# Transformer block with gated recurrence, windowed attention, feed-forward and final normalisation

A Trainium2 kernel in raw Bass, and a series of changes to it. Each change is traced through the code, then its result is given.

The kernel walks the sequence in superblocks of `T = 512` tokens, the last one peeled off by `over_superblocks`, and each engine runs its own program in one block. The sync engine loads weights and inputs, the scalar and vector engines split each weight unit into a high and a low part, and the tensor engine adds three products per block into the PSUM banks `M`, while `X` holds transposes, attention scores and the recurrence's products. In the recurrence each head has `NCH = 8` chunks: `update` forms the chunk products, the vector engine folds them one by one into `st`, and `output` multiplies those states with the queries. The GPSIMD engine builds the masks and constants, prepares the keys and carries state from one superblock to the next. All order between engines comes from explicit semaphore counts, whose targets are mostly computed from `it`, the head, the step or the slot.

## The inputs

The reference program's inputs, by name, type and shape:

~~~text
x: float32 [1, 2048, 1024]
ln1_g: float32 [1, 1024]
w_in: float32 [1, 1024, 2816]
lb_logits: float32 [2, 512]
hgrn_norm_g: float32 [1, 512]
attn_sinks: float32 [1, 8]
attn_norm_g: float32 [1, 512]
w_out: float32 [1, 1024, 1024]
ln2_g: float32 [1, 1024]
w_gate: float32 [1, 1024, 2816]
w_up: float32 [1, 1024, 2816]
w_down: float32 [1, 2816, 1024]
final_g: float32 [1024]
~~~

## The kernel

This version passes the check below. Parts that the changes do not touch are left out, as marked.

~~~python
from contextlib import ExitStack
import concourse.bass as bass
from concourse import mybir
F32 = mybir.dt.float32
F32R = mybir.dt.float32r
I32 = mybir.dt.int32
ALU = mybir.AluOpType
ACT = mybir.ActivationFunctionType
AX_X = mybir.AxisListType.X
P = 128
T = 512
TB = T // P
CHUNK = 64
NCH = T // CHUNK
HEADS = 4
KV = 2
PAIRS = 4
BLOCK = 128
EPS = 1e-6
MASKED = -1e30
STEPS = PAIRS * TB
IN_GROUPS = 22
K_SLOT, V_SLOT = 0, 2
Q_SLOT = (1, 3, 8, 13)
F_SLOT = (4, 9, 14, 18)
SPLIT = 7
OUT_A = 22
A_UNITS = 4
A_KS = ((0, 1), (2, 4), (5, 6), (3, 7))
A_PLAN = {22: (0, 1), 23: (2,), 24: (4, 5), 25: (6,), 26: (7, 3)}
A_LAST = (1, 4, 6, 3)
XT_SLOT = 19
SLOTS = 27
SCORE, PROBS, P_TURN, PV = 2, 3, 4, 5
BV_TURN = 3
SWA_SUM, SWA_MUL = 21, 22
KEY_PRODUCTS, V_TURN, KEYS, UPDATE, OUTPUT, NORM_SUM, NORM_MUL = 2, 3, 3, 4, 5, 6, 7
PREP_PART = 3
FINAL_SUM, FINAL_TURN = 0, 2
def unit_made_at(slot):
    return {23: None, 24: 25, 25: 26, 26: None}.get(slot, slot + 2)
def column_of(slot):
    if slot == K_SLOT:
        return 2560
    if slot == V_SLOT:
        return 2688
    if slot in Q_SLOT:
        return 2048 + P * Q_SLOT.index(slot)
    a, part = head_part(slot)
    return (512, 0, 1024, 1536)[part] + P * a
def head_part(slot):
    for a, first in enumerate(F_SLOT):
        if 0 <= slot - first < 4:
            return a, slot - first
    return None, None
def head_at(slot, offset):
    return F_SLOT.index(slot - offset) if slot - offset in F_SLOT else None
def step_at(slot, first):
    return slot - first if 0 <= slot - first < STEPS else None
def is_first(n):
    return isinstance(n, int) and n == 0
def block_program(nc, x, ln1_g, w_in, lb_logits, hgrn_norm_g, attn_sinks, attn_norm_g, w_out, ln2_g,
                  w_gate, w_up, w_down, final_g, out):
    S, D = x.shape[1], x.shape[2]
    FF = w_gate.shape[2]
    NSB = S // T
    KD = D // P
    KF = FF // P
    CS = D // P
    assert S % T == 0 and KD == 8 and KF % 2 == 0 and TB == CS // 2
    DOWN_PARTS = [min(8, KF - k) for k in range(0, KF, 8)]
    ND = len(DOWN_PARTS)
    OUT_B = OUT_A + A_UNITS
    FFN0 = OUT_B + CS - 4
    DOWN0 = FFN0 + 2 * KF
    UNITS = DOWN0 + CS * ND
    assert DOWN_PARTS[1] == 8
    assert UNITS % 2 == 0 and DOWN0 % 2 == 0 and FFN0 % 2 == 0 and (2 * ND) % 2 == 0
    UH = UNITS // 2
    GROUPS = DOWN0
    DPARTS = CS * ND
# ... lines 82 to 89 left out
    with ExitStack() as ctx:
        def sb(name, shape, dt=F32):
            return ctx.enter_context(nc.sbuf_tensor(name, shape, dt))
        def sem(name):
            return ctx.enter_context(nc.semaphore(name))
        def sems(name, n):
            return [sem(f"{name}{i}") for i in range(n)]
        h = sb("h", [P, KD, T])
        uhi = sb("uhi", [P, KD, T], F32R)
        ulo = sb("ulo", [P, KD, T], F32R)
        raw = [sb(f"raw{i}", [P, 8, P]) for i in range(2)]
        whi = [sb(f"whi{i}", [P, 8, P], F32R) for i in range(2)]
        wlo = [sb(f"wlo{i}", [P, 8, P], F32R) for i in range(2)]
        xs = [sb(f"xs{i}", [P, D]) for i in range(2)]
        os_ = [sb(f"os{i}", [P, D]) for i in range(2)]
        keyz = sb("keyz", [P, KV, 2, T + BLOCK])
        vals = sb("vals", [P, TB + 1, KV * 64])
        kst = sb("kst", [P, TB, P])
        g1row = sb("g1row", [P, D])
        state = sb("state", [P, HEADS, P])
        gu = [sb(f"gu{i}", [P, T]) for i in range(2)]
        dist = sb("dist", [P, 2 * BLOCK])
        dist0 = sb("dist0", [P, 2 * BLOCK])
        ident = sb("ident", [P, P])
        ones = sb("ones", [P, P])
        causal = sb("causal", [P, P])
        g2 = sb("g2", [P, KD]); gf = sb("gf", [P, KD])
        ga = sb("ga", [P, HEADS]); gb = sb("gb", [P, PAIRS])
        lbl = sb("lbl", [P, 2, HEADS]); lbs = sb("lbs", [P, 4, HEADS])
        f_mul = sb("f_mul", [P, HEADS]); f_add = sb("f_add", [P, HEADS])
        sinks = sb("sinks", [P, 8]); nsinks = sb("nsinks", [P, 8])
        epst = sb("epst", [P, 1])
        xss = sb("xss", [P, 1]); xnrm = sb("xnrm", [P, 1]); xrn = sb("xrn", [P, 1])
# ... lines 123 to 129 left out
        ctx.enter_context(nc.sbuf_tensor("arena", [P, 2 * KF, T], F32))
# ... lines 131 to 134 left out
        if len(free_tiles) < 28:
            extra = ctx.enter_context(nc.sbuf_tensor("extra", [P, 28 - len(free_tiles), T], F32))
            base = nc.sbuf_base - 4 * T * (28 - len(free_tiles))
            free_tiles += [base + 4 * T * k for k in range(28 - len(free_tiles))]
        def tile(name, shape=(P, T)):
            return nc.alloc_sbuf_tensor_at(name, list(shape), F32, offset=free_tiles.pop(0))
        forget, key, cuminv, gateq, ivT, iv, sqo = (
            tile(n) for n in ("forget", "key", "cuminv", "gateq", "ivT", "iv", "sqo"))
        kstate = forget
        amask = tile("amask", (P, TB, P))
# ... lines 145 to 160 left out
        M = [ctx.enter_context(nc.psum_tensor(f"M{i}", [P, T], F32)) for i in range(4)]
        X = [ctx.enter_context(nc.psum_tensor(f"X{i}", [P, T], F32)) for i in range(4)]
        LAST_BANKS = (X[2:4], M[2:4], M[0:2], X[0:2])
        s_par = sem("s_par")
        s_idn = sem("s_idn")
        s_ini = sem("s_ini")
        s_ini2 = sem("s_ini2")
        s_ini3 = sem("s_ini3")
# ... lines 169 to 180 left out
        s_xr = sem("s_xr")
        s_xn = sem("s_xn")
        s_ptr0 = sem("s_ptr0")
        s_xh = sems("s_xh", 4)
        s_xtr = sem("s_xtr")
        s_xT = sem("s_xT")
        s_nsum = sem("s_nsum")
        s_root = sem("s_root")
        s_rroot = sem("s_rroot")
        s_xuhi = sem("s_xuhi")
        s_xulo = sem("s_xulo")
        s_uhi = sem("s_uhi")
        s_ulo = sem("s_ulo")
        s_kcar = sem("s_kcar")
        s_vcar = sem("s_vcar")
        s_k = sem("s_k")
        s_bvT = sem("s_bvT")
        s_vtr = sem("s_vtr")
        s_vals = sem("s_vals")
        s_q = sem("s_q")
        s_score = sem("s_score")
        s_bias = sem("s_bias")
        s_mx = sem("s_mx")
        s_nm = sem("s_nm")
        s_nms = sem("s_nms")
        s_exp = sem("s_exp")
        s_den = sem("s_den")
        s_rd = sem("s_rd")
        s_prob = sem("s_prob")
        s_ptr = sem("s_ptr")
        s_pT = sem("s_pT")
        s_pv = sem("s_pv")
# ... lines 213 to 238 left out
        s_ktr = sem("s_ktr")
        s_kz = sem("s_kz")
        s_a = sem("s_a")
        s_am = sem("s_am")
        s_upd = sem("s_upd")
        s_st = sem("s_st")
        s_scar = sem("s_scar")
        s_o = sem("s_o")
# ... lines 247 to 256 left out
        s_hsq = sem("s_hsq")
        s_hacc = sem("s_hacc")
        s_gate = sems("s_gate", 2)
        s_up = sems("s_up", 2)
        s_silu = sems("s_silu", 2)
        s_prod = sems("s_prod", 2)
        s_ahi = sems("s_ahi", 2)
        s_alo = sems("s_alo", 2)
        s_h2 = sems("s_h2", 2)
        s_h2sq = sems("s_h2sq", 2)
        s_h2acc = sems("s_h2acc", 2)
        s_fin = sems("s_fin", 2)
        s_ftr = sem("s_ftr")
        s_osa = sem("s_osa")
        s_osb = sem("s_osb")
        INI, DST = 9, 4
        block = ctx.enter_context(nc.Block())
        def wait_group_read(eng, it, slot):
            a, part = head_part(slot)
            if slot == K_SLOT:
                eng.wait_ge(s_k, it * 4 + 4)
            elif slot == V_SLOT:
                eng.wait_ge(s_bvT, it + 1)
            elif slot in Q_SLOT:
                eng.wait_ge(s_q, it * PAIRS + Q_SLOT.index(slot) + 1)
            else:
                eng.wait_ge((s_tf, s_qs, s_iv, s_gs)[part], it * HEADS + a + 1)
        def wait_unit_used(eng, it, n):
            eng.wait_ge(s_group, it * GROUPS + n - 1)
        def over_superblocks(eng, prologue, body):
            prologue()
            if NSB > 1:
                with eng.Fori(0, NSB - 1) as it:
                    body(it, False)
            body(NSB - 1, True)
        @block.sync
        def _(sp):
            sp.dma_start(g1row[:, :], ln1_g[0, :].partition_broadcast(P)).then_inc(s_g1, 16)
            def load(it, s, k, src, nb=8, dst=None):
                if not is_first(it * UH + k):
                    sp.wait_ge(s_lo[s], it * UH + k)
                sp.dma_start(raw[s][:, 0:nb, :] if dst is None else dst, src).then_inc(s_raw[s], 16)
            def load_x(it, b, dst, done):
                sp.dma_start(dst[:, :], x_t[bass.ds(it * TB + b, 1), :, :].rearrange("o p d -> (o p) d")
                             ).then_inc(done, 16)
            def load_half(it, half, b):
                if half:
                    sp.wait_ge(s_xtr, it * 2 * TB + b + 1)
                else:
                    sp.wait_ge(s_ptr0, it * 2 * TB + 2 * TB)
                sp.dma_start(xh[b], x_half[bass.ds(it * TB + b, 1), half:half + 1, :, :].rearrange("o h p d -> (o h p) d")
                             ).then_inc(s_xh[b], 16)
            def load_in(it, units):
                for n in units:
                    load(it, n % 2, n // 2, w_in_k[:, :, column_of(n):column_of(n) + P])
# ... lines 312 to 314 left out
            for dst, src in ((g2, ln2_g), (ga, hgrn_norm_g), (gb, attn_norm_g)):
                sp.dma_start(dst[:, :], src.rearrange("o (k p) -> p (o k)", p=P),
                             allow_slow_non_contiguous=True).then_inc(s_par, 16)
            sp.dma_start(gf[:, :], final_g.rearrange("(k p) -> p k", p=P),
                         allow_slow_non_contiguous=True).then_inc(s_par, 16)
            for l in range(2):
                sp.dma_start(lbl[:, l, :], lb_logits[l, :].rearrange("(k p) -> p k", p=P),
                             allow_slow_non_contiguous=True).then_inc(s_par, 16)
            sp.dma_start(sinks[:, :], attn_sinks[0, :].partition_broadcast(P)).then_inc(s_par, 16)
            def prologue():
                load_in(0, (1,))
                for b in range(2, TB):
                    load_x(0, b, first_x[b], s_x0[b])
                load_in(0, range(2, SPLIT + 2))
# ... lines 329 to 358 left out
        def _(pe):
            mm, tr = nc.tensor.matmul, nc.tensor.transpose
            def product(bank, s, hi, lo, kb, first, last):
                mm(bank, whi[s][:, kb, :], hi, start=first, stop=False)
                mm(bank, whi[s][:, kb, :], lo, start=False, stop=False)
                return mm(bank, wlo[s][:, kb, :], hi, start=False, stop=last)
            def spread(bank, factors, done):
                for b in range(TB):
                    last = mm(bank[:, b * P:(b + 1) * P], factors[:, b:b + 1].broadcast_to([P, P]), ident[:, :],
                              start=True, stop=True)
                last.then_inc(done, 1)
            def sums_spread(bank, squares, done):
                mm(bank[:, :], ones[:, :], squares, start=True, stop=True).then_inc(done, 1)
            def sums(bank, squares, done):
                for b in range(TB):
                    last = mm(bank[:, b:b + 1], squares[:, b * P:(b + 1) * P], ones[:, 0:1], start=True, stop=True)
                last.then_inc(done, 1)
            def prep(it, b, tile=xs[1]):
                pe.wait_ge(s_xn, it * TB + b + 2)
                for half in range(2):
                    if not is_first(it * 2 * TB + 2 * b):
                        pe.wait_ge(s_xulo, it * 2 * TB + 2 * b - 1 + half)
                    for c in range(4):
                        k = 4 * half + c
                        last = tr(X[2 + half][:, c * P:(c + 1) * P], tile[:, k * P:(k + 1) * P], ident[:, :])
                    last.then_inc(s_ptr0, 1)
# ... lines 385 to 396 left out
            def out_a(it, k, first, last_k):
# ... lines 398 to 402 left out
                else:
                    pe.wait_ge(s_yblo, it * PAIRS + k - HEADS + 1)
                pe.wait_ge(s_lo[unit % 2], it * UH + unit // 2 + 1)
                for c in (1, 2, 0, 3):
                    if first and c < 3:
                        wait_group_read(pe, it, {1: 19, 2: 20, 0: 21}[c])
                    if first and c == 3:
                        pe.wait_ge(s_oT, it * PAIRS + PAIRS)
                    last = product(M[c][:, :], unit % 2, yhi[:, k, :], ylo[:, k, :], 4 * kk + c, first, last_k)
                return last
            def v_values(it):
                pe.wait_ge(s_bvT, it + 1)
                if not is_first(it):
                    pe.wait_ge(s_rroot, it * 2)
                for b in range(TB):
                    last = tr(X[1][:, b * P:(b + 1) * P], ivT[:, b * P:(b + 1) * P], ident[:, :])
                last.then_inc(s_vtr, 1)
            def scores(it, i):
# ... lines 421 to 423 left out
                if b == 0:
                    pe.wait_ge(s_q, it * PAIRS + p + 1)
                if i:
                    pe.wait_ge(s_bias, it * STEPS + i)
# ... lines 428 to 440 left out
            def pv(it, i):
                p, b = divmod(i, TB)
                g = p // 2
                pe.wait_ge(s_pT, it * STEPS + i + 1)
                if b == 0 and p:
                    pe.wait_ge(s_oT, it * PAIRS + p)
                for par in range(2):
                    for kb in range(2):
                        last = mm(M[3][64 * par:64 * par + 64, b * P:(b + 1) * P],
                                  vals[:, b + kb, 64 * g:64 * g + 64],
                                  pT[i % 2][:, (2 * par + kb) * P:(2 * par + kb + 1) * P],
# ... lines 452 to 462 left out
            def keys(it, a):
                pe.wait_ge(s_key, it * HEADS + a + 1)
                pe.wait_ge(s_qdec, it * HEADS + a + 1)
                if a:
                    pe.wait_ge(s_y1, it * HEADS + a)
                else:
                    pe.wait_ge(s_osa, it * TB + 1)
                for b in range(TB):
                    last = mm(X[2][:, b * P:(b + 1) * P], key[:, b * P:(b + 1) * P],
                              qdec[a % 2][:, b * P:(b + 1) * P], start=True, stop=True)
                last.then_inc(s_a, 1)
            def key_turn(it, a):
                pe.wait_ge(s_kst, it * HEADS + a + 1)
                pe.wait_ge(s_ivt, it * HEADS + a + 1)
                for b in range(TB):
                    last = tr(X[3][:, b * P:(b + 1) * P], kstate[:, b * P:(b + 1) * P], ident[:, :])
                last.then_inc(s_ktr, 1)
            def update(it, a):
                pe.wait_ge(s_kz, it * HEADS + a + 1)
                pe.wait_ge(s_am, it * HEADS + a + 1)
                for b in range(TB):
                    for c in range(2):
                        rows = slice(CHUNK * c, CHUNK * c + CHUNK)
                        last = mm(X[2 + c][:, b * P:(b + 1) * P], kst[rows, b, :], iv[rows, b * P:(b + 1) * P],
                                  start=True, stop=True)
                last.then_inc(s_upd, 1)
            def output(it, a):
                pe.wait_ge(s_st, it * NCH * HEADS + NCH * a + NCH - 1)
                for b in range(TB):
                    mm(X[2][:, b * P:(b + 1) * P], iv[:, b * P:(b + 1) * P], amask[:, b, :],
                       start=(b == 0), stop=False, skip_group_check=True)
                for n in range(NCH):
                    before = state[:, a, :] if n == 0 else st[(n - 1) // 4][:, (n - 1) % 4, :]
                    last = mm(X[2][:, n * CHUNK:(n + 1) * CHUNK], before,
                              qdec[a % 2][:, n * CHUNK:(n + 1) * CHUNK],
                              start=False, stop=(n == NCH - 1), skip_group_check=True)
                last.then_inc(s_o, 1)
            def head_sum(it, a):
                pe.wait_ge(s_sq, it * HEADS + a + 1)
                pe.wait_ge(s_st, it * NCH * HEADS + NCH * a + NCH)
                sums(X[3], sqo, s_asum)
            def head_mul(it, a):
                pe.wait_ge(s_arr, it * HEADS + a + 1)
                spread(X[3], hrnrm, s_amul)
            def x_turn(it, j):
                half, b = divmod(j, TB)
                pe.wait_ge(s_xh[b], it * 32 + 16 * half + 16)
                if j:
# ... lines 511 to 516 left out
            def final_sum(it):
                for half in range(2):
                    pe.wait_ge(s_h2acc[half], it * (KD // 2) + KD // 2 + 1)
                sums(X[1], sacc, s_nsum)
            def final_turn(it, b, banks):
                for s in s_fin:
                    pe.wait_ge(s, it * (KD // 2) + KD // 2)
                for half, bank in enumerate(banks):
                    for c in range(4):
                        last = tr(bank[:, c * P:(c + 1) * P], h[:, 4 * half + c, b * P:(b + 1) * P],
                                  ident[:, :])
                    last.then_inc(s_ftr, 1)
            def slots(it, first, end, former=None):
                for slot in range(first, end):
# ... lines 531 to 546 left out
                    if slot == SWA_SUM:
                        pe.wait_ge(s_oacc, it * (PAIRS - 1) + PAIRS - 1)
                        sums(X[1], qT[0], s_ssum)
                    if slot == SWA_MUL:
# ... lines 551 to 572 left out
            def out_b(it):
                for c, bank in zip(range(4, CS), (1, 2, 3, 0)):
                    n = OUT_B + c - 4
                    if bank == 1:
                        pe.wait_ge(s_yb, it * PAIRS + PAIRS)
                    if bank == 0:
                        pe.wait_ge(s_xT, it * 2 * TB + 2 * TB)
# ... lines 580 to 583 left out
            def ffn_group(it, jj, n):
                pe.wait_ge(s_lo[n % 2], it * UH + FFN0 // 2 + 2 * jj + n // 2 + 1)
                for k in range(KD):
                    if is_first(jj) and n == 0:
                        pe.wait_ge(s_ulo, it * KD + k + 1)
                    last = product(M[n][:, :], n % 2, uhi[:, k, :], ulo[:, k, :], k, k == 0, k == KD - 1)
                last.then_inc(s_group, 1)
# ... lines 591 to 627 left out
            def prologue():
                pe.wait_ge(s_idn, 3)
                for b in range(TB):
                    prep(0, b, first_x[b])
                pe.wait_ge(s_ini, INI)
                slots(0, 0, SPLIT)
            over_superblocks(pe, prologue, body)
        @block.scalar
        def _(act):
            A = nc.scalar.activation
# ... lines 638 to 640 left out
            def make_hi(it, s, k, nb=8):
                act.wait_ge(s_raw[s], it * (UH * 16) + k * 16 + 16)
                A(whi[s][:, 0:nb, :], raw[s][:, 0:nb, :], ACT.Copy).then_inc(s_hi[s], 1)
            def prep(it, b, src=xs[0], dump=xdump):
                if is_first(it):
# ... lines 646 to 653 left out
            def first_hi(b):
                for half in range(2):
                    act.wait_ge(s_ptr0, 2 * b + half + 1)
                    A(uhi[:, 4 * half:4 * half + 4, b * P:(b + 1) * P],
                      X[2 + half][:, :].rearrange("p (c t) -> p c t", c=4), ACT.Copy).then_inc(s_xuhi, 1)
            def head_group(it, a, part, bank):
                if part == 0:
# ... lines 661 to 667 left out
                if part == 2:
                    if a:
                        act.wait_ge(s_ivtr, it * HEADS + a)
                    A(ivT[:, :], bank, ACT.Copy).then_inc(s_iv, 1)
                if part == 3:
                    if a >= 2:
                        act.wait_ge(s_yalo, it * HEADS + a - 1)
                    A(gate[a % 2][:, :], bank, ACT.Tanh, scale=0.5).then_inc(s_tg, 1)
            def iv_turn(it, a):
                act.wait_ge(s_ivtr, it * HEADS + a + 1)
                if a:
                    act.wait_ge(s_o, it * HEADS + a)
                A(iv[:, :], X[3][:, :], ACT.Copy).then_inc(s_ivt, 1)
            def key_turn(it, a):
                act.wait_ge(s_ktr, it * HEADS + a + 1)
                if a:
                    act.wait_ge(s_upd, it * HEADS + a)
                A(kst[:, :, :], X[3][:, :].rearrange("p (b k) -> p b k", b=TB), ACT.Copy).then_inc(s_kz, 1)
            def output(it, a):
                act.wait_ge(s_o, it * HEADS + a + 1)
                if a:
                    act.wait_ge(s_asum, it * HEADS + a)
                A(sqo[:, :], X[2][:, :], ACT.Square).then_inc(s_sq, 1)
            def head_sum(it, a):
                act.wait_ge(s_asum, it * HEADS + a + 1)
                if a:
                    act.wait_ge(s_arr, it * HEADS + a)
                A(hnrm[:, :], X[3][:, 0:TB], ACT.Sqrt, scale=1.0 / P, bias=epst[:, 0:1]).then_inc(s_aroot, 1)
            def head_mul(it, a):
                act.wait_ge(s_ya, it * HEADS + a + 1)
                A(yhi[:, a, :], gate[a % 2][:, :], ACT.Copy).then_inc(s_yahi, 1)
            def scores(it, i):
                w = i % 2
# ... lines 701 to 708 left out
            def p_turn(it, i):
                act.wait_ge(s_ptr, it * STEPS + i + 1)
                if i >= 2:
                    act.wait_ge(s_pv, it * STEPS + i - 1)
                A(pT[i % 2][:, :], X[1][:, :], ACT.Copy).then_inc(s_pT, 1)
            def pv(it, i):
                if i % TB == TB - 1:
                    p = i // TB
                    act.wait_ge(s_oT, it * PAIRS + p + 1)
                    A(qT[p][:, :], oT[p][:, :], ACT.Square).then_inc(s_osq, 1)
            def swa_hi(it, p):
                act.wait_ge(s_yb, it * PAIRS + p + 1)
                A(yhi[:, HEADS + p, :], oT[p][:, :], ACT.Copy).then_inc(s_ybhi, 1)
            def x_turn(it, j):
                half, b = divmod(j, TB)
                act.wait_ge(s_xtr, it * 2 * TB + j + 1)
                A(h[:, 4 * half:4 * half + 4, b * P:(b + 1) * P],
                  X[0][:, :].rearrange("p (c t) -> p c t", c=4), ACT.Copy).then_inc(s_xT, 1)
            def final_sum(it):
                act.wait_ge(s_nsum, it * 2 + 2)
                act.wait_ge(s_rroot, it * 2 + 1)
                A(nrm[:, :], X[1][:, 0:TB], ACT.Sqrt, scale=1.0 / D, bias=epst[:, 0:1]).then_inc(s_root, 1)
            def final_turn(it, b, banks):
                act.wait_ge(s_rroot, it * 2 + 2)
                act.wait_ge(s_ftr, it * 2 * TB + 2 * b + 1)
                act.wait_ge(s_out[b % 2], it * 32 + 16 * (b // 2) + 16)
                A(os_[b % 2][:, 0:D // 2], banks[0][:, :], ACT.Copy, scale=rnrm[:, b:b + 1]).then_inc(s_osa, 1)
            def store(it, b):
                act.wait_ge(s_osa, it * TB + b + 2)
                act.wait_ge(s_osb, it * TB + b + 2)
                act.dma_start(out_t[bass.ds(it * TB + b, 1), :, :].rearrange("o p d -> (o p) d"),
                              os_[b % 2][:, :]).then_inc(s_out[b % 2], 16)
            def slots(it, first, end, former=None):
                for slot in range(first, end):
# ... lines 743 to 752 left out
                    if slot == V_SLOT:
                        A(ivT[:, :], bank, ACT.Copy).then_inc(s_bvT, 1)
                    if slot == BV_TURN:
                        act.wait_ge(s_vtr, it + 1)
                        act.wait_ge(s_vcar, it + 1)
                        A(vals[:, 1:TB + 1, :], X[1][:, :].rearrange("p (b k) -> p b k", b=TB),
                          ACT.Copy).then_inc(s_vals, 1)
                    if slot in Q_SLOT:
                        A(qT[Q_SLOT.index(slot)][:, :], bank, ACT.Copy).then_inc(s_q, 1)
                    a, part = head_part(slot)
                    if a is not None:
# ... lines 764 to 792 left out
            def out_b(it):
                wait_unit_used(act, it, OUT_B + 1)
                make_hi(it, (OUT_B + 1) % 2, (OUT_B + 1) // 2)
                for c in range(CS):
# ... lines 797 to 800 left out
                    act.wait_ge(s_h, it * KD + c + 1)
                    A(uhi[:, c, :], h[:, c, :], ACT.Copy, scale=g2[:, c:c + 1]).then_inc(s_uhi, 1)
                    if c >= 2:
                        act.wait_ge(s_hacc, it * KD + c - 1)
                    A(sqs[c % 2][:, :], h[:, c, :], ACT.Square).then_inc(s_hsq, 1)
            def ffn_hi(it, jj, m):
                act.wait_ge(s_group, it * GROUPS + FFN0 + 4 * jj + m + 1)
                make_hi(it, m % 2, 2 * jj + (FFN0 + 2 + m) // 2)
            def silu(it, jj, j):
                act.wait_ge(s_gate[j], it * (KF // 2) + jj + 1)
                A(gu[j][:, :], gu[j][:, :], ACT.Silu).then_inc(s_silu[j], 1)
            def down_his(it, cc, units):
                for m in units:
                    act.wait_ge(s_dpart, it * DPARTS + cc * (2 * ND) + m - 1)
                    make_hi(it, m % 2, cc * ND + DOWN0 // 2 + m // 2, DOWN_PARTS[m % ND])
# ... lines 816 to 851 left out
            def prologue():
# ... lines 853 to 860 left out
                first_hi(TB - 1)
                act.wait_ge(s_ini, INI)
                act.wait_ge(s_ini2, 3)
                A(lbs[:, 0:2, :], lbs[:, 2:4, :], ACT.Exp).then_inc(s_ini3, 1)
# ... lines 865 to 867 left out
        def _(dve):
            V = nc.vector
# ... lines 870 to 890 left out
            def make_lo(it, s, k, nb=8):
                dve.wait_ge(s_hi[s], it * UH + k + 1)
                V.tensor_tensor(wlo[s][:, 0:nb, :], raw[s][:, 0:nb, :], whi[s][:, 0:nb, :].bitcast(F32),
                                ALU.subtract).then_inc(s_lo[s], 1)
            def prep(it, b, src=xs[0], dst=xs[1]):
                dve.wait_ge(s_xroot, it * TB + b + 1)
                if not is_first(it * TB + b):
                    dve.wait_ge(s_xn, it * TB + b + 1)
                V.reciprocal(xrn[:, :], xnrm[:, :]).then_inc(s_xr, 1)
                dve.wait_ge(s_xr, it * TB + b + 1)
                V.scalar_tensor_tensor(out=dst[:, :], in0=src[:, :], scalar=xrn[:, 0:1], in1=g1row[:, :],
                                       op0=ALU.mult, op1=ALU.mult).then_inc(s_xn, 1)
# ... lines 903 to 913 left out
            def denominators(it, i):
                w = i % 2
                dve.wait_ge(s_exp, it * STEPS + i + 1)
                V.tensor_tensor(den[:, :], rs[:, w, :], es[:, :], ALU.add).then_inc(s_den, 1)
                dve.wait_ge(s_den, it * STEPS + i + 1)
                if i:
                    dve.wait_ge(s_prob, it * STEPS + i)
                V.reciprocal(rd[:, :], den[:, :]).then_inc(s_rd, 1)
# ... lines 922 to 945 left out
            def head_group(it, a, part, bank):
                n = it * HEADS + a
                w = a % 2
                if part == 0:
# ... lines 950 to 953 left out
                    if a >= 2:
                        dve.wait_ge(s_kst, n - 1)
                    for c in range(NCH):
                        r = slice(c * CHUNK, (c + 1) * CHUNK)
                        last = V.tensor_tensor_scan(cum[w][:, r], forget[:, r], ones[:, 0:CHUNK], 1.0, ALU.mult, ALU.mult)
                    last.then_inc(s_cum, 1)
                if part == 1:
# ... lines 961 to 968 left out
                if part in (1, 2):
                    half = slice((part - 1) * (T // 2), part * (T // 2))
                    dve.wait_ge(s_cum, n + 1)
                    if a:
# ... lines 973 to 978 left out
            def keys(it, a):
                n = it * HEADS + a
                dve.wait_ge(s_a, n + 1)
                if a:
                    dve.wait_ge(s_o, n)
                V.tensor_tensor(amask[:, :, :].bitcast(I32),
                                X[2][:, :].rearrange("p (b c) -> p b c", b=TB).bitcast(I32),
                                causal[:, :].bitcast(I32).rearrange("p (o c) -> p o c", o=1)
                                .broadcast_to([P, TB, P]), ALU.bitwise_and).then_inc(s_am, 1)
            def update(it, a):
                n = it * HEADS + a
                s0 = it * (NCH * HEADS) + NCH * a
                if a:
                    dve.wait_ge(s_scar, n)
                    dve.wait_ge(s_o, n)
                dve.wait_ge(s_upd, n + 1)
                for c in range(NCH):
                    before = state[:, a, :] if c == 0 else st[(c - 1) // 4][:, (c - 1) % 4, :]
                    if c:
                        dve.wait_ge(s_st, s0 + c)
                    last_token = (c + 1) * CHUNK - 1
                    V.scalar_tensor_tensor(out=st[c // 4][:, c % 4, :], in0=before,
                                           scalar=cum[a % 2][:, last_token:last_token + 1],
                                           in1=X[2 + c % 2][:, (c // 2) * P:(c // 2 + 1) * P],
                                           op0=ALU.mult, op1=ALU.add).then_inc(s_st, 1)
            def output(it, a):
                n = it * HEADS + a
                dve.wait_ge(s_sq, n + 1)
                dve.wait_ge(s_gs, n + 1)
                V.scalar_tensor_tensor(out=gate[a % 2][:, :], in0=X[2][:, :], scalar=ga[:, a:a + 1],
                                       in1=gate[a % 2][:, :], op0=ALU.mult, op1=ALU.mult).then_inc(s_y1, 1)
            def head_sum(it, a):
                n = it * HEADS + a
                dve.wait_ge(s_aroot, n + 1)
                if a:
                    dve.wait_ge(s_amul, n)
                V.reciprocal(hrnrm[:, :], hnrm[:, :]).then_inc(s_arr, 1)
            def head_mul(it, a):
                n = it * HEADS + a
                dve.wait_ge(s_amul, n + 1)
                dve.wait_ge(s_y1, n + 1)
                V.tensor_tensor(gate[a % 2][:, :], gate[a % 2][:, :], X[3][:, :], ALU.mult).then_inc(s_ya, 1)
            def head_lo(it, a):
                dve.wait_ge(s_yahi, it * HEADS + a + 1)
                V.tensor_tensor(ylo[:, a, :], gate[a % 2][:, :], yhi[:, a, :].bitcast(F32),
                                ALU.subtract).then_inc(s_yalo, 1)
            def swa_mul(it, p):
                dve.wait_ge(s_osq, it * PAIRS + p + 1)
                V.scalar_tensor_tensor(out=oT[p][:, :], in0=oT[p][:, :], scalar=gb[:, p:p + 1],
                                       in1=X[1][:, :], op0=ALU.mult, op1=ALU.mult).then_inc(s_yb, 1)
            def swa_lo(it, p):
                dve.wait_ge(s_ybhi, it * PAIRS + p + 1)
                V.tensor_tensor(ylo[:, HEADS + p, :], oT[p][:, :], yhi[:, HEADS + p, :].bitcast(F32),
                                ALU.subtract).then_inc(s_yblo, 1)
            def final_sum(it):
                dve.wait_ge(s_root, it * 2 + 2)
                V.reciprocal(rnrm[:, :], nrm[:, :]).then_inc(s_rroot, 1)
            def final_turn(it, b, banks):
                dve.wait_ge(s_rroot, it * 2 + 2)
                dve.wait_ge(s_ftr, it * 2 * TB + 2 * b + 2)
                dve.wait_ge(s_out[b % 2], it * 32 + 16 * (b // 2) + 16)
                V.tensor_scalar(os_[b % 2][:, D // 2:D], banks[1][:, :], rnrm[:, b:b + 1], None,
                                ALU.mult).then_inc(s_osb, 1)
# ... lines 1042 to 1110 left out
            def u_lo(it, c):
                dve.wait_ge(s_uhi, it * KD + c + 1)
                V.scalar_tensor_tensor(out=ulo[:, c, :], in0=h[:, c, :], scalar=g2[:, c:c + 1],
                                       in1=uhi[:, c, :].bitcast(F32), op0=ALU.mult,
                                       op1=ALU.subtract).then_inc(s_ulo, 1)
            def ffn_lo(it, jj, m):
                dve.wait_ge(s_group, it * GROUPS + FFN0 + 4 * jj + m + 1)
                make_lo(it, m % 2, 2 * jj + (FFN0 + 2 + m) // 2)
            def read_gate(it, jj, j):
                if not is_first(jj):
                    dve.wait_ge(s_alo[j], it * (KF // 2) + jj)
                V.tensor_tensor(gu[j][:, :], M[2 * j][:, :], factors, ALU.mult).then_inc(s_gate[j], 1)
# ... lines 1123 to 1135 left out
            def down_los(it, cc, units):
                for m in units:
                    dve.wait_ge(s_dpart, it * DPARTS + cc * (2 * ND) + m - 1)
                    make_lo(it, m % 2, cc * ND + DOWN0 // 2 + m // 2, DOWN_PARTS[m % ND])
                    if (m - 1) % ND == 0:
                        add_block(it, cc, (m - 1) // ND - 1)
# ... lines 1142 to 1190 left out
            def prologue():
# ... lines 1192 to 1197 left out
                prep_split(0, TB - 1)
                dve.wait_ge(s_ini, INI)
                dve.wait_ge(s_dst, DST)
                parameters()
                slots(0, 0, SPLIT)
            dve.wait_ge(s_g1, 16)
            over_superblocks(dve, prologue, body)
        @block.gpsimd
        def _(pool):
            G = nc.gpsimd
            for s in s_h2acc:
                pool.sem_inc(s, 1)
            G.memset(ident[:, :], 0.0).then_inc(s_idn, 1)
            G.memset(epst[:, :], EPS).then_inc(s_idn, 1)
            pool.wait_ge(s_idn, 2)
            G.affine_select(out=ident[:, :], in_=ident[:, :], compare_op=ALU.not_equal, fill=1.0, base=0,
                            pattern=[[-1, P]], channel_multiplier=1).then_inc(s_idn, 1)
            G.memset(ones[:, :], 1.0).then_inc(s_ini, 1)
            G.memset(keyz[:, :, :, :], 0.0).then_inc(s_ini, 1)
            G.memset(vals[:, :, :], 0.0).then_inc(s_ini, 1)
            G.memset(state[:, :, :], 0.0).then_inc(s_ini, 1)
            G.memset(causal[:, :], -1.0).then_inc(s_ini, 1)
            G.iota(dist[:, :].bitcast(I32), [[1, 2 * BLOCK]], base=-BLOCK, channel_multiplier=-1).then_inc(s_ini, 1)
            pool.wait_ge(s_ini, 6)
            G.affine_select(out=causal[:, :], in_=causal[:, :], compare_op=ALU.is_ge, fill=0.0, base=0,
                            pattern=[[1, P]], channel_multiplier=-1).then_inc(s_ini, 1)
            G.tensor_copy(dist0[:, :], dist[:, :].bitcast(I32)).then_inc(s_ini, 1)
            pool.wait_ge(s_ini, 8)
            G.memset(causal[0:CHUNK, CHUNK:P], 0.0).then_inc(s_ini, 1)
            G.affine_select(out=dist0[:, :], in_=dist0[:, :], compare_op=ALU.is_ge, fill=MASKED, base=BLOCK,
                            pattern=[[-1, 2 * BLOCK]], channel_multiplier=1).then_inc(s_dst, 1)
            pool.wait_ge(s_dst, 1)
            G.affine_select(out=dist[:, :], in_=dist0[:, :], compare_op=ALU.is_ge, fill=MASKED, base=-1,
                            pattern=[[1, 2 * BLOCK]], channel_multiplier=-1).then_inc(s_dst, 1)
            pool.wait_ge(s_dst, 2)
            G.tensor_copy(dist0[:, BLOCK:2 * BLOCK], dist[:, BLOCK:2 * BLOCK]).then_inc(s_dst, 1)
            G.memset(dist0[:, 0:BLOCK], MASKED).then_inc(s_dst, 1)
            pool.wait_ge(s_dst, 4)
            pool.wait_ge(s_ini, 9)
            def copy(out, in_):
                return G.tensor_tensor(out, in_, ones[:, 0:1].broadcast_to(list(in_.shape)), ALU.mult)
            keys_all = keyz[:, :, :, :].rearrange("p g r t -> p (g r) t")
            def key_steps(it, a):
                n = it * HEADS + a
                pool.wait_ge(s_f, n + 1)
                if a:
                    pool.wait_ge(s_a, n)
                G.tensor_tensor(key[:, :], ones[:, 0:1].broadcast_to([P, T]), forget[:, :],
                                ALU.subtract).then_inc(s_key0, 1)
                pool.wait_ge(s_key0, n + 1)
                pool.wait_ge(s_inv, 2 * n + 2)
                G.tensor_tensor(key[:, :], key[:, :], cuminv[:, :], ALU.mult).then_inc(s_key, 1)
                pool.wait_ge(s_key, n + 1)
                ends = cum[a % 2][:, :].rearrange("p (c t) -> p c t", c=NCH)[:, :, CHUNK - 1:CHUNK]
                G.tensor_tensor(kstate[:, :].rearrange("p (c t) -> p c t", c=NCH),
                                key[:, :].rearrange("p (c t) -> p c t", c=NCH),
                                ends.broadcast_to([P, NCH, CHUNK]), ALU.mult).then_inc(s_kst, 1)
            def normalise(it, i):
                pool.wait_ge(s_rd, it * STEPS + i + 1)
                halves = pr[i % 2][:, :].rearrange("p (h k) -> p h k", h=2)
                G.tensor_tensor(halves, halves, rd[:, :].rearrange("p (h o) -> p h o", o=1)
                                .broadcast_to([P, 2, 2 * BLOCK]), ALU.mult).then_inc(s_prob, 1)
                if i == (PAIRS - 1) * TB + 1:
                    pool.wait_ge(s_bias, it * STEPS + i)
                    copy(dist0[:, :], dist[:, :]).then_inc(s_dist, 1)
            def carry_state(it, a):
                n = it * HEADS + a
                pool.wait_ge(s_o, n + 1)
                pool.wait_ge(s_st, it * (NCH * HEADS) + NCH * (a + 1))
                copy(state[:, a, :], st[1][:, 3, :]).then_inc(s_scar, 1)
            def slots(it, first, end):
                for slot in range(first, end):
                    if slot == 0:
                        if not is_first(it):
                            pool.wait_ge(s_score, it * STEPS)
                        copy(keys_all[:, :, 0:BLOCK], keys_all[:, :, T:T + BLOCK]).then_inc(s_kcar, 1)
                        if not is_first(it):
                            pool.wait_ge(s_pv, it * STEPS)
                        copy(vals[:, 0, :], vals[:, TB, :]).then_inc(s_vcar, 1)
                    i = step_at(slot, PROBS)
# ... lines 1278 to 1284 left out
                    if i is not None and i % TB == TB - 1 and i >= TB:
                        p = i // TB
                        pool.wait_ge(s_osq, it * PAIRS + p + 1)
                        if p >= 2:
                            pool.wait_ge(s_oacc, it * (PAIRS - 1) + p - 1)
                        G.tensor_tensor(qT[0][:, :], qT[0][:, :], qT[p][:, :], ALU.add).then_inc(s_oacc, 1)
            acc = sacc[:, 0:T]
            def body(it, final):
                slots(it, SPLIT, SLOTS)
                for c in range(KD):
                    pool.wait_ge(s_hsq, it * KD + c + 1)
                    if c == 0:
                        pool.wait_ge(s_out[0], it * 32 + 16)
                        copy(acc, sqs[0][:, :]).then_inc(s_hacc, 1)
                    else:
                        pool.wait_ge(s_hacc, it * KD + c)
                        G.tensor_tensor(acc, acc, sqs[c % 2][:, :], ALU.add).then_inc(s_hacc, 1)
                for c in range(KD):
                    pool.wait_ge(s_h2sq[c % 2], it * (KD // 2) + c // 2 + 1)
                    if c == 0:
                        pool.wait_ge(s_nsum, it * 2 + 1)
                        copy(acc, sqs[0][:, :]).then_inc(s_h2acc[0], 1)
                    else:
                        pool.wait_ge(s_h2acc[(c - 1) % 2], it * (KD // 2) + (c - 1) // 2 + 2)
                        G.tensor_tensor(acc, acc, sqs[c % 2][:, :], ALU.add).then_inc(s_h2acc[c % 2], 1)
                if not final:
                    slots(it + 1, 0, SPLIT)
            over_superblocks(pool, lambda: slots(0, 0, SPLIT), body)
_INS = ['x', 'ln1_g', 'w_in', 'lb_logits', 'hgrn_norm_g', 'attn_sinks', 'attn_norm_g', 'w_out', 'ln2_g', 'w_gate',
        'w_up', 'w_down', 'final_g']
def kernel(**inputs):
# ... lines 1316 to 1321 left out
    for name in _INS:
        a = _np.ascontiguousarray(inputs[name])
        arrays[f"in_{name}_dram"] = a
        args.append(nc.dram_tensor(f"in_{name}_dram", a.shape, _mybir.dt.from_np(a.dtype), kind="ExternalInput").ap())
    shape = inputs["x"].shape
    args.append(nc.dram_tensor("out_0_dram", shape, _mybir.dt.float32, kind="ExternalOutput").ap())
# ... lines 1328 to 1331 left out
~~~

## The check

Each version is built for the chip and then run in the instruction-level simulator with its race detector on. The run must end, and the outputs must be finite and agree with the reference within bounds. A version can fail by a data race (a PSUM bank conflict among them), a semaphore race, a deadlock, NaN or inf, wrong values, a read of memory that it has not written, or a refusal by the build. The simulator fills memory that was never written with NaN and refuses most reads of bytes that still belong to an earlier tile.

## Change 1, to the kernel above

~~~diff
--- before.py
+++ after.py
@@ -480,18 +480,21 @@
             def update(it, a):
                 pe.wait_ge(s_kz, it * HEADS + a + 1)
                 pe.wait_ge(s_am, it * HEADS + a + 1)
-                for b in range(TB):
-                    for c in range(2):
-                        rows = slice(CHUNK * c, CHUNK * c + CHUNK)
-                        last = mm(X[2 + c][:, b * P:(b + 1) * P], kst[rows, b, :], iv[rows, b * P:(b + 1) * P],
-                                  start=True, stop=True)
-                last.then_inc(s_upd, 1)
+                for half in range(2):
+                    for b in range(2 * half, 2 * half + 2):
+                        for c in range(2):
+                            rows = slice(CHUNK * c, CHUNK * c + CHUNK)
+                            last = mm(X[2 + c][:, b * P:(b + 1) * P], kst[rows, b, :], iv[rows, b * P:(b + 1) * P],
+                                      start=True, stop=True)
+                    last.then_inc(s_upd, 1)
             def output(it, a):
-                pe.wait_ge(s_st, it * NCH * HEADS + NCH * a + NCH - 1)
+                pe.wait_ge(s_st, it * NCH * HEADS + NCH * a + 4)
                 for b in range(TB):
                     mm(X[2][:, b * P:(b + 1) * P], iv[:, b * P:(b + 1) * P], amask[:, b, :],
                        start=(b == 0), stop=False, skip_group_check=True)
                 for n in range(NCH):
+                    if n > 4:
+                        pe.wait_ge(s_st, it * NCH * HEADS + NCH * a + n)
                     before = state[:, a, :] if n == 0 else st[(n - 1) // 4][:, (n - 1) % 4, :]
                     last = mm(X[2][:, n * CHUNK:(n + 1) * CHUNK], before,
                               qdec[a % 2][:, n * CHUNK:(n + 1) * CHUNK],
@@ -681,7 +684,7 @@
             def key_turn(it, a):
                 act.wait_ge(s_ktr, it * HEADS + a + 1)
                 if a:
-                    act.wait_ge(s_upd, it * HEADS + a)
+                    act.wait_ge(s_upd, it * 2 * HEADS + 2 * a)
                 A(kst[:, :, :], X[3][:, :].rearrange("p (b k) -> p b k", b=TB), ACT.Copy).then_inc(s_kz, 1)
             def output(it, a):
                 act.wait_ge(s_o, it * HEADS + a + 1)
@@ -991,8 +994,9 @@
                 if a:
                     dve.wait_ge(s_scar, n)
                     dve.wait_ge(s_o, n)
-                dve.wait_ge(s_upd, n + 1)
                 for c in range(NCH):
+                    if c % 4 == 0:
+                        dve.wait_ge(s_upd, it * 2 * HEADS + 2 * a + c // 4 + 1)
                     before = state[:, a, :] if c == 0 else st[(c - 1) // 4][:, (c - 1) % 4, :]
                     if c:
                         dve.wait_ge(s_st, s0 + c)
~~~

The change makes `update` signal `s_upd` once per half, lets the vector engine start its state steps after the first half, and lets `output` begin once `s_st` counts four steps. Two things are to be checked: whether every read of `X[2]` by the vector engine's `update` precedes the first matmul of `output` into it, and whether second-half matmuls stay clear of the vector engine's reads of `X[2]` and `X[3]`.

The vector engine's `update` reads `in1=X[2 + c % 2][:, (c // 2) * P:(c // 2 + 1) * P]`, so steps 0, 2, 4 and 6 read `X[2]`, and each step adds one to `s_st`. `output` now waits for `it * NCH * HEADS + NCH * a + 4`, which covers steps 0 to 3. Steps 4 and 6 read columns 256 to 511, which the `amask` matmuls of `b` 2 and 3 overwrite unordered. That is a fault, but `output` comes after `update`, so the next one is met earlier.

In `update` the first half ends with `last.then_inc(s_upd, 1)`, and the second half's matmuls into columns 256 to 511 of `X[2]` and `X[3]` follow with no wait. On that first count the vector engine's step 0 reads columns 0 to 127 of `X[2]`. The columns are disjoint, yet `[P, T]` in `F32` is 2048 bytes per partition, one whole bank. The Trainium skill's PSUM page states that two engines on one bank and quadrant collide whichever bytes they touch. Nothing orders step 0's read against the matmul of `b` 3 into `X[2]`, so the two race.

Verdict: it fails with a data race.

Result: the version failed with a data race.

~~~text
PsumBankConflict: PSUM bank conflict (core 0): DVE READ(X2) and the earlier PE WRITE(X2) both use PSUM bank 6, partitions 0-31, and nothing orders them: the earlier instruction is PE instruction #321 and engine DVE is only synchronized with PE instructions through #318. Two engines may not access one 2048-byte PSUM bank within the same 32-partition quadrant at the same time, reads included and whether or not their bytes overlap (here partitions 0-127 on PE and 0-127 on DVE): the bank is one single-ported RAM per partition and the hardware does not arbitrate. On trn2 the NEFF runs to completion and NRT reports TRAINIUM_NC_ERROR_TYPE_PSUM_COLLISION (NRT_EXEC_COMPLETED_WITH_ERR, code 1004), a colliding read can return corrupted data and a colliding Activation or DVE write is mostly dropped; measured for every pairing of a PE write, an Activation read or write and a DVE read or write in one block, clean across quadrants and across banks. Order the two with a semaphore wait, or put them on different banks. (neuron-cc's scheduler fences such pairs, in a pass concourse does not run; Tile serializes the accesses to each PSUM bank.)
[cut]
~~~

## Change 2, to the kernel above

~~~diff
--- before.py
+++ after.py
@@ -104,7 +104,7 @@
         os_ = [sb(f"os{i}", [P, D]) for i in range(2)]
         keyz = sb("keyz", [P, KV, 2, T + BLOCK])
         vals = sb("vals", [P, TB + 1, KV * 64])
-        kst = sb("kst", [P, TB, P])
+        kstz = sb("kstz", [P, TB, 2, P])
         g1row = sb("g1row", [P, D])
         state = sb("state", [P, HEADS, P])
         gu = [sb(f"gu{i}", [P, T]) for i in range(2)]
@@ -269,7 +269,7 @@
         s_ftr = sem("s_ftr")
         s_osa = sem("s_osa")
         s_osb = sem("s_osb")
-        INI, DST = 9, 4
+        INI, DST = 10, 4
         block = ctx.enter_context(nc.Block())
         def wait_group_read(eng, it, slot):
             a, part = head_part(slot)
@@ -478,20 +478,22 @@
                     last = tr(X[3][:, b * P:(b + 1) * P], kstate[:, b * P:(b + 1) * P], ident[:, :])
                 last.then_inc(s_ktr, 1)
             def update(it, a):
-                pe.wait_ge(s_kz, it * HEADS + a + 1)
+                pe.wait_ge(s_kz, it * 2 * HEADS + 2 * a + 2)
                 pe.wait_ge(s_am, it * HEADS + a + 1)
-                for b in range(TB):
-                    for c in range(2):
-                        rows = slice(CHUNK * c, CHUNK * c + CHUNK)
-                        last = mm(X[2 + c][:, b * P:(b + 1) * P], kst[rows, b, :], iv[rows, b * P:(b + 1) * P],
+                for half in range(2):
+                    for n in range(4):
+                        b, c = divmod(4 * half + n, 2)
+                        last = mm(X[2 + half][:, n * P:(n + 1) * P], kstz[:, b, c, :], iv[:, b * P:(b + 1) * P],
                                   start=True, stop=True)
-                last.then_inc(s_upd, 1)
+                    last.then_inc(s_upd, 1)
             def output(it, a):
-                pe.wait_ge(s_st, it * NCH * HEADS + NCH * a + NCH - 1)
+                pe.wait_ge(s_st, it * NCH * HEADS + NCH * a + 4)
                 for b in range(TB):
                     mm(X[2][:, b * P:(b + 1) * P], iv[:, b * P:(b + 1) * P], amask[:, b, :],
                        start=(b == 0), stop=False, skip_group_check=True)
                 for n in range(NCH):
+                    if n > 4:
+                        pe.wait_ge(s_st, it * NCH * HEADS + NCH * a + n)
                     before = state[:, a, :] if n == 0 else st[(n - 1) // 4][:, (n - 1) % 4, :]
                     last = mm(X[2][:, n * CHUNK:(n + 1) * CHUNK], before,
                               qdec[a % 2][:, n * CHUNK:(n + 1) * CHUNK],
@@ -681,8 +683,11 @@
             def key_turn(it, a):
                 act.wait_ge(s_ktr, it * HEADS + a + 1)
                 if a:
-                    act.wait_ge(s_upd, it * HEADS + a)
-                A(kst[:, :, :], X[3][:, :].rearrange("p (b k) -> p b k", b=TB), ACT.Copy).then_inc(s_kz, 1)
+                    act.wait_ge(s_upd, it * 2 * HEADS + 2 * a)
+                for c in range(2):
+                    r = slice(64 * c, 64 * c + 64)
+                    A(kstz[r, :, c, :], X[3][r, :].rearrange("p (b k) -> p b k", b=TB),
+                      ACT.Copy).then_inc(s_kz, 1)
             def output(it, a):
                 act.wait_ge(s_o, it * HEADS + a + 1)
                 if a:
@@ -991,15 +996,16 @@
                 if a:
                     dve.wait_ge(s_scar, n)
                     dve.wait_ge(s_o, n)
-                dve.wait_ge(s_upd, n + 1)
                 for c in range(NCH):
+                    if c % 4 == 0:
+                        dve.wait_ge(s_upd, it * 2 * HEADS + 2 * a + c // 4 + 1)
                     before = state[:, a, :] if c == 0 else st[(c - 1) // 4][:, (c - 1) % 4, :]
                     if c:
                         dve.wait_ge(s_st, s0 + c)
                     last_token = (c + 1) * CHUNK - 1
                     V.scalar_tensor_tensor(out=st[c // 4][:, c % 4, :], in0=before,
                                            scalar=cum[a % 2][:, last_token:last_token + 1],
-                                           in1=X[2 + c % 2][:, (c // 2) * P:(c // 2 + 1) * P],
+                                           in1=X[2 + c // 4][:, (c % 4) * P:(c % 4 + 1) * P],
                                            op0=ALU.mult, op1=ALU.add).then_inc(s_st, 1)
             def output(it, a):
                 n = it * HEADS + a
@@ -1215,10 +1221,11 @@
             G.memset(ones[:, :], 1.0).then_inc(s_ini, 1)
             G.memset(keyz[:, :, :, :], 0.0).then_inc(s_ini, 1)
             G.memset(vals[:, :, :], 0.0).then_inc(s_ini, 1)
+            G.memset(kstz[:, :, :, :], 0.0).then_inc(s_ini, 1)
             G.memset(state[:, :, :], 0.0).then_inc(s_ini, 1)
             G.memset(causal[:, :], -1.0).then_inc(s_ini, 1)
             G.iota(dist[:, :].bitcast(I32), [[1, 2 * BLOCK]], base=-BLOCK, channel_multiplier=-1).then_inc(s_ini, 1)
-            pool.wait_ge(s_ini, 6)
+            pool.wait_ge(s_ini, 7)
             G.affine_select(out=causal[:, :], in_=causal[:, :], compare_op=ALU.is_ge, fill=0.0, base=0,
                             pattern=[[1, P]], channel_multiplier=-1).then_inc(s_ini, 1)
             G.tensor_copy(dist0[:, :], dist[:, :].bitcast(I32)).then_inc(s_ini, 1)
~~~

The change replaces `kst` with a zero-padded `kstz`, gives each half of the chunks its own bank in `update`, starts `output` earlier, and adds a memset counted in `s_ini`. Two things are to be checked: whether each Pool wait on `s_ini` covers the writes of `causal` and `dist0` that the following instructions need, and whether `s_st` at four covers every read of `X[2]` before `output` overwrites it.

Pool increments `s_ini` for `ones`, `keyz`, `vals`, `kstz`, `state`, the memset of `causal` and the `iota` into `dist`. These are seven, and `pool.wait_ge(s_ini, 7)` covers them before the select on `causal` (eighth) and the copy into `dist0` (ninth). The next wait is still `pool.wait_ge(s_ini, 8)`. With seven already counted, the select on `causal` alone satisfies it. That is enough for `G.memset(causal[0:CHUNK, CHUNK:P], 0.0)`, but the instruction after it, `G.affine_select(out=dist0[:, :], in_=dist0[:, :], ...)`, reads `dist0`, whose copy is the ninth increment. The Trainium skill's GPSIMD page states that completion gates only what waits on the instruction's semaphore and does not hold back the next Pool instruction. The read of `dist0` is therefore unordered with its write.

For `X[2]`, steps `c` of 0 to 3 read `X[2 + c // 4]`, which is `X[2]`, and steps 4 to 7 read `X[3]`. Four counts of `s_st` for the head cover every read of `X[2]`, so that place holds. The race on `dist0` lies in the setup, ahead of it.

Verdict: it fails with a data race.

Result: the version failed with a data race.

~~~text
RaceCondition: Single-core race (core 0)
READ(dist0) without proper synchronization with prior op WRITE(dist0) which is Pool instruction #17, but this READ is only synchronized with Pool instructions through #16.
Prior Instruction I-7882 :  PL TensorCopy out=[dt.float32@dist0_set:[[256, 128], [1, 256]]] in=[dt.int32@dist_set:[[256, 128], [1, 256]]]  update:S[s_ini]++1
Current Instruction I-7885 :  PL TensorScalarAffineSelect out=[dt.float32@dist0_set:[[256, 128], [1, 256]]] in=[R[Pool_val_-246811958_7886], dt.float32@dist0_set:[[256, 128], [1, 256]]] base=128 pattern=[[-1, 256]] channel_multiplier=1 compare_op=AluOpType.is_ge fill_value=nan  update:S[s_dst]++1
~~~

## Change 3, to the kernel above

~~~diff
--- before.py
+++ after.py
@@ -104,7 +104,7 @@
         os_ = [sb(f"os{i}", [P, D]) for i in range(2)]
         keyz = sb("keyz", [P, KV, 2, T + BLOCK])
         vals = sb("vals", [P, TB + 1, KV * 64])
-        kst = sb("kst", [P, TB, P])
+        kstz = sb("kstz", [P, TB, 2, P])
         g1row = sb("g1row", [P, D])
         state = sb("state", [P, HEADS, P])
         gu = [sb(f"gu{i}", [P, T]) for i in range(2)]
@@ -269,7 +269,7 @@
         s_ftr = sem("s_ftr")
         s_osa = sem("s_osa")
         s_osb = sem("s_osb")
-        INI, DST = 9, 4
+        INI, DST = 10, 4
         block = ctx.enter_context(nc.Block())
         def wait_group_read(eng, it, slot):
             a, part = head_part(slot)
@@ -478,20 +478,22 @@
                     last = tr(X[3][:, b * P:(b + 1) * P], kstate[:, b * P:(b + 1) * P], ident[:, :])
                 last.then_inc(s_ktr, 1)
             def update(it, a):
-                pe.wait_ge(s_kz, it * HEADS + a + 1)
+                pe.wait_ge(s_kz, it * 2 * HEADS + 2 * a + 2)
                 pe.wait_ge(s_am, it * HEADS + a + 1)
-                for b in range(TB):
-                    for c in range(2):
-                        rows = slice(CHUNK * c, CHUNK * c + CHUNK)
-                        last = mm(X[2 + c][:, b * P:(b + 1) * P], kst[rows, b, :], iv[rows, b * P:(b + 1) * P],
+                for half in range(2):
+                    for n in range(4):
+                        b, c = divmod(4 * half + n, 2)
+                        last = mm(X[2 + half][:, n * P:(n + 1) * P], kstz[:, b, c, :], iv[:, b * P:(b + 1) * P],
                                   start=True, stop=True)
-                last.then_inc(s_upd, 1)
+                    last.then_inc(s_upd, 1)
             def output(it, a):
-                pe.wait_ge(s_st, it * NCH * HEADS + NCH * a + NCH - 1)
+                pe.wait_ge(s_st, it * NCH * HEADS + NCH * a + 4)
                 for b in range(TB):
                     mm(X[2][:, b * P:(b + 1) * P], iv[:, b * P:(b + 1) * P], amask[:, b, :],
                        start=(b == 0), stop=False, skip_group_check=True)
                 for n in range(NCH):
+                    if n > 4:
+                        pe.wait_ge(s_st, it * NCH * HEADS + NCH * a + n)
                     before = state[:, a, :] if n == 0 else st[(n - 1) // 4][:, (n - 1) % 4, :]
                     last = mm(X[2][:, n * CHUNK:(n + 1) * CHUNK], before,
                               qdec[a % 2][:, n * CHUNK:(n + 1) * CHUNK],
@@ -681,8 +683,11 @@
             def key_turn(it, a):
                 act.wait_ge(s_ktr, it * HEADS + a + 1)
                 if a:
-                    act.wait_ge(s_upd, it * HEADS + a)
-                A(kst[:, :, :], X[3][:, :].rearrange("p (b k) -> p b k", b=TB), ACT.Copy).then_inc(s_kz, 1)
+                    act.wait_ge(s_upd, it * 2 * HEADS + 2 * a)
+                for c in range(2):
+                    r = slice(64 * c, 64 * c + 64)
+                    A(kstz[r, :, c, :], X[3][r, :].rearrange("p (b k) -> p b k", b=TB),
+                      ACT.Copy).then_inc(s_kz, 1)
             def output(it, a):
                 act.wait_ge(s_o, it * HEADS + a + 1)
                 if a:
@@ -991,15 +996,16 @@
                 if a:
                     dve.wait_ge(s_scar, n)
                     dve.wait_ge(s_o, n)
-                dve.wait_ge(s_upd, n + 1)
                 for c in range(NCH):
+                    if c % 4 == 0:
+                        dve.wait_ge(s_upd, it * 2 * HEADS + 2 * a + c // 4 + 1)
                     before = state[:, a, :] if c == 0 else st[(c - 1) // 4][:, (c - 1) % 4, :]
                     if c:
                         dve.wait_ge(s_st, s0 + c)
                     last_token = (c + 1) * CHUNK - 1
                     V.scalar_tensor_tensor(out=st[c // 4][:, c % 4, :], in0=before,
                                            scalar=cum[a % 2][:, last_token:last_token + 1],
-                                           in1=X[2 + c % 2][:, (c // 2) * P:(c // 2 + 1) * P],
+                                           in1=X[2 + c // 4][:, (c % 4) * P:(c % 4 + 1) * P],
                                            op0=ALU.mult, op1=ALU.add).then_inc(s_st, 1)
             def output(it, a):
                 n = it * HEADS + a
@@ -1215,14 +1221,15 @@
             G.memset(ones[:, :], 1.0).then_inc(s_ini, 1)
             G.memset(keyz[:, :, :, :], 0.0).then_inc(s_ini, 1)
             G.memset(vals[:, :, :], 0.0).then_inc(s_ini, 1)
+            G.memset(kstz[:, :, :, :], 0.0).then_inc(s_ini, 1)
             G.memset(state[:, :, :], 0.0).then_inc(s_ini, 1)
             G.memset(causal[:, :], -1.0).then_inc(s_ini, 1)
             G.iota(dist[:, :].bitcast(I32), [[1, 2 * BLOCK]], base=-BLOCK, channel_multiplier=-1).then_inc(s_ini, 1)
-            pool.wait_ge(s_ini, 6)
+            pool.wait_ge(s_ini, 7)
             G.affine_select(out=causal[:, :], in_=causal[:, :], compare_op=ALU.is_ge, fill=0.0, base=0,
                             pattern=[[1, P]], channel_multiplier=-1).then_inc(s_ini, 1)
             G.tensor_copy(dist0[:, :], dist[:, :].bitcast(I32)).then_inc(s_ini, 1)
-            pool.wait_ge(s_ini, 8)
+            pool.wait_ge(s_ini, 9)
             G.memset(causal[0:CHUNK, CHUNK:P], 0.0).then_inc(s_ini, 1)
             G.affine_select(out=dist0[:, :], in_=dist0[:, :], compare_op=ALU.is_ge, fill=MASKED, base=BLOCK,
                             pattern=[[-1, 2 * BLOCK]], channel_multiplier=1).then_inc(s_dst, 1)
@@ -1233,7 +1240,7 @@
             G.tensor_copy(dist0[:, BLOCK:2 * BLOCK], dist[:, BLOCK:2 * BLOCK]).then_inc(s_dst, 1)
             G.memset(dist0[:, 0:BLOCK], MASKED).then_inc(s_dst, 1)
             pool.wait_ge(s_dst, 4)
-            pool.wait_ge(s_ini, 9)
+            pool.wait_ge(s_ini, 10)
             def copy(out, in_):
                 return G.tensor_tensor(out, in_, ones[:, 0:1].broadcast_to(list(in_.shape)), ALU.mult)
             keys_all = keyz[:, :, :, :].rearrange("p g r t -> p (g r) t")
~~~

The change replaces `kst` with a zero-padded `kstz`, puts chunks 0 to 3 in `X[2]` and 4 to 7 in `X[3]`, starts `output` after four state steps, and renumbers the `s_ini` waits. Two things are to be checked: whether the vector engine's last read of `X[2]` in `update` precedes `output`'s first matmul, and whether the `kstz` rows that `key_turn` never writes are zero whenever `update` reads them.

In the vector engine's `update`, steps 0 to 3 read `X[2 + c // 4]` as `X[2]` and steps 4 to 7 read `X[3]`. Each adds one to `s_st`, eight per head, and `output` starts with `pe.wait_ge(s_st, it * NCH * HEADS + NCH * a + 4)`, so the read at step 3 precedes its first matmul. While steps 0 to 3 read `X[2]`, the second half of the tensor engine's `update` writes `X[3]`, another bank, and step 4 waits for the second `s_upd`. For `n > 4`, the wait for `NCH * a + n` covers step `n - 1`, which writes the state read there.

`key_turn` writes rows 0 to 63 of `kstz` at `c` 0 and rows 64 to 127 at `c` 1. The other rows keep the zeros of `G.memset(kstz[:, :, :, :], 0.0)`. That memset is one of exactly ten `s_ini` increments, and the scalar and tensor prologues both wait for `INI`, now 10. The zeros are thus complete before `key_turn` or `update` runs, and a 128-row product equals the 64-row one.

Verdict: it passes the check.

Result: the version passed the check.

## Change 4, on top of change 3

~~~diff
--- before.py
+++ after.py
@@ -269,7 +269,7 @@
         s_ftr = sem("s_ftr")
         s_osa = sem("s_osa")
         s_osb = sem("s_osb")
-        INI, DST = 10, 4
+        INI, DST = 9, 4
         block = ctx.enter_context(nc.Block())
         def wait_group_read(eng, it, slot):
             a, part = head_part(slot)
~~~

The change lowers `INI`, the count of `s_ini` that the tensor, scalar and vector engines wait for in their prologues, from 10 to 9. Two things are to be checked: whether the memset of `causal[0:CHUNK, CHUNK:P]` is ordered before the vector engine's `keys` reads `causal`, and whether a count of 9 guarantees that the memsets of `ones`, `keyz`, `vals`, `kstz` and `state` are complete.

`G.memset(causal[0:CHUNK, CHUNK:P], 0.0)` is the tenth increment of `s_ini`, so a wait for 9 does not cover it. The vector engine reads `causal` in `keys`, after `dve.wait_ge(s_a, n + 1)`. The tensor engine signals `s_a` from its own `keys`, which first waits for `s_key` at `it * HEADS + a + 1`. Pool raises `s_key` in `key_steps`, which is defined and called after `pool.wait_ge(s_ini, 10)`. With exactly ten increments, that wait includes the memset, so the chain from `s_ini` through `s_key` and `s_a` orders it before the read.

The memsets of `ones`, `keyz`, `vals`, `kstz` and `state`, the memset of `causal` and the `iota` are the first seven increments. Pool waits for `s_ini` at 7 before it issues the select on `causal` and the copy into `dist0`, and for 9 before the corner memset. A count of 9 can therefore only be those seven plus these two, all complete. `dist` and `dist0` have their own count, `DST` of 4 on `s_dst`, which the vector engine's prologue still awaits. Its four increments come from Pool instructions issued after the corner memset, and the Trainium skill's PSUM page calls the GpSimd queue strict FIFO, so a vector read of `causal` after that wait and before `keys` would be ordered too.

Verdict: it passes the check.

Result: the version passed the check.
